# A change to a kernel

A Trainium2 kernel in raw Bass. Each change is traced through the code before it is run; then its result is given, and at the end why.

## The inputs

From the reference program:

~~~python
D_MODEL = 1024
BATCH = 1
SEQ = 256
DEPTH = 2
CONV_WIDTH = D_MODEL // 2
CONV_HEADS = 8
CONV_K = 3
POOL_WIDTH = D_MODEL // 2
POOL_WINDOWS = (2, 4, 8, 16)
POOL_GROUPS = len(POOL_WINDOWS)
POOL_GROUP_DIM = POOL_WIDTH // POOL_GROUPS
MIX_WIDTH = CONV_WIDTH + POOL_WIDTH
IN_COLS = 4 * CONV_WIDTH + 2 * POOL_WIDTH
NORM_EPS = 1e-6
N_MIXERS = 4
HEAD_DIM = 64
Q_BLOCK = 128
D_FF = 2816
EPS = 1e-6
NEG = -1e30
FORCE = 1e9
NSA_HQ = 16
NSA_HKV = 4
CMP_BLOCK = 32
CMP_STRIDE = 16
CMP_HIDDEN = 256
SEL_BLOCK = 64
SEL_TOPK = 16
NSA_WINDOW = 512
NSA_IN = NSA_HQ * HEAD_DIM + 6 * NSA_HKV * HEAD_DIM + 3 * NSA_HQ
DIFF_H = 8
DIFF_IN = 3 * DIFF_H * 2 * HEAD_DIM
GDN_H = 8
GDN_DK = 128
GDN_DV = 128
GDN_CONV = 4
GDN_CHUNK = 64
GDN_QKV = GDN_H * (2 * GDN_DK + GDN_DV)
GDN_IN = GDN_QKV + 2 * GDN_H + GDN_H * GDN_DV
SWA_HQ = 16
SWA_HKV = 4
SWA_WINDOW = 128
SWA_IN = (SWA_HQ + 2 * SWA_HKV) * HEAD_DIM
f32 = jnp.float32
_drawn_inputs = setup_inputs
def setup_inputs(seed=0):
    out = dict(first_inputs(seed))
    for name, value in second_inputs(seed + 1).items():
        if name != "x":
            out[name + "_2"] = value
    return out
def setup_inputs(seed=0):
    import zlib
    import numpy as np
    out = dict(_drawn_inputs(seed))
    spreads = {}
    factors = {'g_post': 2.785,
     'ffn1_norm_2': 5.364,
     'mix_norm_2': 3.338,
     'ffn2_norm_2': 6.351,
     'nsa_q_norm_2': 8.0,
     'nsa_k_norm_2': 8.0,
     'nsa_cmp_pos_2': 8.0,
     'diff_q_norm_2': 5.885,
     'diff_k_norm_2': 7.162,
     'diff_subln_2': 7.621}
    for name, (base, spread) in spreads.items():
        noise = np.random.default_rng([zlib.crc32(name.encode()), seed]).standard_normal(out[name].shape)
        drawn = base * np.exp(spread * noise) if base else spread * noise
        out[name] = __import__('jax').numpy.asarray(drawn.astype(out[name].dtype))
    for name, factor in factors.items():
        out[name] = (out[name] * factor).astype(out[name].dtype)
    return out
~~~

## The kernel

This version passes the check below. Parts that the changes do not touch are left out, as marked.

~~~python
import math
from contextlib import ExitStack
import concourse.bass as bass
from concourse import mybir
from concourse.alu_op_type import AluOpType as ALU
F32 = mybir.dt.float32
F32R = mybir.dt.float32r
I32 = mybir.dt.int32
ACT = mybir.ActivationFunctionType
AX = mybir.AxisListType
P = 128
T = 256
TT = T // P
D = 1024
KD = D // P
# ... lines 16 to 20 left out
DFF = 2816
NPAIR = DFF // 256
DH = 64
HQ = 16
HKV = 4
G = HQ // HKV
CMP_HIDDEN = 256
CMP_TILES = 32 * DH // P
NCMP = T // 16 - 1
# ... lines 30 to 33 left out
RAW = 3
SPL = 3
LEAD = SPL - 1
CH = 2048
CC = 256
A_GPRE, A_GPOST, A_F1, A_MIX, A_F2, A_POOL, A_CONV, A_N = 0, 16, 32, 48, 64, 80, 88, 112
B_BADA, B_POS, B_NQ, B_NK, B_DQ, B_DK, B_SUB, B_N = 0, 48, 80, 81, 84, 85, 86, 87
IN1_ORDER = [8, 9, 0, 1, 4, 5, 10, 11, 6, 7, 2, 3]
DIFF_ORDER = [0, 4, 1, 5, 8, 2, 6, 9, 3, 7, 10, 11]
NHP = DIFF_H // 2
SEED = 0x5F3759DF - 0x400000 - 2 ** 31
# ... lines 45 to 51 stand in the diff
NSA_ORDER = [6, 8, 0, 10, 7, 1, 9, 4, 2, 5, 3]
N_NSA_SQ = 1 + HKV
ENTRY_FFN = {0: 0, 1: 2, 2: 3, 3: 5}
ENTRY_NSA, ENTRY_DIFF = 1, 4
# ... lines 56 to 59 left out
        self.sem, self.n, self.it, self.per = sem, 0, None, 0
# ... lines 61 to 65 left out
        return n if self.it is None else n + self.it * self.per
def stream_items():
    def pair(f):
        return [("pair", f, half) for half in range(2)]
# ... lines 70 to 86 stand in the diff
        if n in GATE_CHUNKS:
            items.append(side.pop(0))
    items += [("w", "out1", 1, c) for c in OUT1_ORDER]
    def ffn(q):
        got = []
        for j in range(NPAIR):
            got += [("w", "fin", q, j, 0), ("w", "fin", q, j, 1)]
            if j:
                got.append(("w", "fout", q, j - 1))
        return got + [("w", "fout", q, NPAIR - 1)]
    items += ffn(0)
    items += [("w", "nsa", c) for c in NSA_ORDER[:10]]
    items += [("w", "cmp", 0, half) for half in range(2)]
    items += [("w", "nsa", NSA_ORDER[10])]
    items += [("w", "cmp", 1, half) for half in range(2)]
    items += [("w", "nsao", c) for c in range(4)]
    items += ffn(1) + ffn(2)
    items += [("w", "diff", c) for c in DIFF_ORDER]
    items += [("w", "diffo", c) for c in range(4)]
    items += ffn(3)
    return items
def two_blocks_kernel(nc, a, out):
    ctx = ExitStack()
    with ctx:
        def sb(name, shape, dt=F32):
            return ctx.enter_context(nc.sbuf_tensor(name, shape, dt))
        def sem(name):
            return ctx.enter_context(nc.semaphore(name))
        x = sb("x", [P, TT, D])
        xn = sb("xn", [P, TT, D])
        proj = sb("proj", [P, 2 * 3072])
        pf = proj[:, :].rearrange("p (k t) -> p k t", t=T)
        raw = sb("raw", [P, RAW, CH])
        whi = sb("whi", [P, SPL, CH], F32R)
        wlo = sb("wlo", [P, SPL, CH], F32R)
        hT = sb("hT", [P, 2, KD, T], F32R)
        hT_hi, hT_lo = hT[:, 0], hT[:, 1]
        sT_hi = sb("sT_hi", [P, KD, T], F32R)
        sT_lo = sb("sT_lo", [P, KD, T], F32R)
# ... lines 126 to 129 left out
        dist = sb("dist", [P, T])
        dist_c = sb("dist_c", [P, TT, NCMP])
        ident = sb("ident", [P, P])
        ones = sb("ones", [P, P])
        colA = sb("colA", [P, A_N])
        colB = sb("colB", [P, B_N])
# ... lines 136 to 140 left out
        cact = sb("cact", [P, KD])
        mod = sb("mod", [P, 24])
        gain1 = sb("gain1", [P, 2, KD])
        shift1 = sb("shift1", [P, 2, KD])
        gate_col = sb("gate_col", [P, KD])
# ... lines 146 to 156 left out
        region = sb("region", [P, 7 * 1024])
        acc_ada = region[:, 0:3072]
        diag = xn[:, 0, :]
        rowsA = region[:, 5120:5120 + P]
# ... lines 161 to 167 stand in the diff
        p0 = proj[:, 16 * T:20 * T].rearrange("p (t n) -> p t n", t=TT)
        z1 = region[:, 6144:7168].rearrange("p (g t) -> p g t", t=T)
        win0 = bias[:, 8:12, :]
        win1 = bias[:, 12:14, :].rearrange("p h n -> p (h n)").rearrange("p (g t) -> p g t", t=P)
        v1 = scratch[:, 0:1024].rearrange("p (g t) -> p g t", t=T)
        silu_a = region[:, 4096:5120].rearrange("p (b n) -> p b n", b=2)
        sact = region[:, 5120:5632]
        h1 = region[:, 5120:7168].rearrange("p (k t) -> p k t", t=T)
        rdiag = xn[:, 0, 0:T]
        rsB = xn[:, 1, 0:T]
        qT = region[:, 0:2048].rearrange("p (h t) -> p h t", t=T)
        kT = region[:, 2048:4096].rearrange("p (h t) -> p h t", t=T)
        sc = region[:, 4096:7168].rearrange("p (b n) -> p b n", b=3)
        pT = scratch.rearrange("p (b n) -> p b n", b=2)
        dsq = pT[:, :, 512:1024]
        cmpR = xn[:, 0, 512:992].rearrange("p (m n) -> p m n", m=CMP_TILES)
# ... lines 184 to 196 left out
        sel = dist[0:HKV * NCMP, 0:240].rearrange("p (f m) -> p f m", f=2)
        vmask = sb("vmask", [8 * NCMP, 8])
        gates = sb("gates", [P, TT, NGATE])
        gatesT = region[0:NGATE, 6144:6144 + T]
# ... lines 201 to 203 left out
        rowsC = cmp_small[0:KD, 0:P]
        otmp = region[:, 6144:6656]
        wtmp = proj[:, wt0:wt0 + 512]
        whi_f, hT_hi_f, sT_hi_f, cmp_hi_f = (v.bitcast(F32) for v in (whi[:, :, :], hT_hi, sT_hi[:, :, :], cmp_hi))
        acc = ctx.enter_context(nc.psum_tensor("acc", [P, 8, 512], F32))
        raw_landed = [sem(f"raw_landed{i}") for i in range(RAW)]
        params_landed = sem("params_landed")
# ... lines 211 to 213 left out
        consts_ready = sem("consts_ready")
# ... lines 215 to 217 left out
        raw_done = sem("raw_done")
# ... lines 219 to 243 left out
        win_ready = sem("win_ready")
        early_landed = sem("early_landed")
        early_ps = sem("early_ps")
        early_cols = sem("early_cols")
# ... lines 248 to 254 stand in the diff
        rows_done = sem("rows_done")
        u_ps = sem("u_ps")
        u_ready = sem("u_ready")
        z_ready = sem("z_ready")
# ... lines 259 to 318 left out
        items = stream_items()
# ... lines 320 to 328 left out
        def source(item):
            if item[0] == "pair":
                f, half = item[1:]
# ... lines 332 to 376 left out
        def gain_at(e):
            return (A_F1, A_MIX, A_F2, A_F1 + KD, A_MIX + KD, A_F2 + KD)[e]
# ... lines 379 to 384 left out
        def transfers(r):
            return 2 if items[r][0] == "pair" else 1
        def landed_value(r, it=0):
            return it * (16 * 6 // RAW) + sum(transfers(q) for q in range(r % RAW, r + 1, RAW)) * 16
        block = ctx.enter_context(nc.Block())
        @block.sync
        def _(sp):
            def load(r):
                if r >= RAW:
                    sp.wait_ge(raw_done, r - RAW + 1)
                src = source(items[r])
                if items[r][0] == "pair":
                    for s in range(2):
                        sp.dma_start(raw_view(r % RAW, src)[:, :, s, :], src[:, :, s, :]).then_inc(raw_landed[r % RAW], 16)
                    return
                sp.dma_start(raw_view(r % RAW, src), src).then_inc(raw_landed[r % RAW], 16)
            def ffn_loads(q, r0):
# ... lines 402 to 405 left out
                with sp.Fori(0, 4) as it:
                    for c in range(6):
                        r, j = r0 + 5 + c, 2 + c // 3
                        sp.wait_ge(raw_done, it * 6 + (r - RAW + 1))
                        if c % 3 < 2:
                            src = w_in_v[:, :, bass.ds(it * (2 * CC) + ((c % 3) * DFF + j * CC), CC)]
                            dst = raw_view(r % RAW, w_in_v[:, :, 0:CC])
                        else:
                            src = w_out_v[:, bass.ds(it * 2 + (j - 1), 1)].rearrange("p c k n -> p (c k) n")
                            dst = raw_view(r % RAW, w_out_v[:, 0])
                        sp.dma_start(dst, src).then_inc(raw_landed[r % RAW], 16)
# ... lines 417 to 419 left out
            while r < len(items):
                if items[r][1] == "fin":
                    ffn_loads(items[r][2], r)
# ... lines 423 to 433 left out
        def _(pool):
            steps = Tally(pool_step)
            def step(ins):
                pool.wait_ge(pool_step, steps.add(ins))
            step(nc.gpsimd.memset(power[:, :], -0.5))
            step(nc.gpsimd.memset(ident[:, :], 0.0))
            step(nc.gpsimd.affine_select(out=ident[:, :], in_=ident[:, :], compare_op=ALU.not_equal, fill=1.0,
                                         base=0, pattern=[[-1, P]], channel_multiplier=1))
# ... lines 442 to 468 stand in the diff
                nc.gpsimd.tensor_tensor(rs[:, at:at + 1], ms[:, at:at + 1], power[:, 0:1], ALU.pow).then_inc(rs_ready, 1)
            def inverse_halves(n, at):
                pool.wait_ge(ss_ready, n + 1)
# ... lines 472 to 477 left out
            def inverse_x(e):
                for tt in range(TT):
# ... lines 480 to 482 left out
                    step(nc.gpsimd.tensor_tensor(rsx[:, tt:tt + 1], mean, power[:, 0:1], ALU.pow))
                    step(nc.gpsimd.tensor_scalar(rsx[:, 2 + tt:3 + tt], rsx[:, tt:tt + 1], 0.5, None, ALU.mult))
                    if e not in (ENTRY_NSA, ENTRY_DIFF):
# ... lines 486 to 495 stand in the diff
                    step(nc.gpsimd.memset(m, 1.0 / w))
                    step(nc.gpsimd.affine_select(out=m, in_=m, compare_op=ALU.is_ge, fill=0.0, base=0,
                                                 pattern=[[1, T]], channel_multiplier=-1))
                    step(nc.gpsimd.affine_select(out=m, in_=m, compare_op=ALU.is_ge, fill=0.0, base=w - 1,
                                                 pattern=[[-1, T]], channel_multiplier=1))
                    step(nc.gpsimd.tensor_tensor(win1[:, g, :], m[:, 0:P], ident[:, :], ALU.subtract))
            def count_windows():
                pool.wait_ge(colsd_ready, 1)
                for g in range(4):
                    m = win0[:, g, :]
                    step(nc.gpsimd.tensor_tensor(m[:, 0:16], m[:, 0:16], count_fix[:, g, :], ALU.mult))
# ... lines 507 to 512 stand in the diff
            pool.dma_start(w2[:, :, :, :], a["nsa_cmp_w2_2"][0].rearrange("v (k p) d -> p v k d", p=P))\
               .then_inc(wsmall_landed, 16)
            pool.dma_start(lam[:, :, :], a["diff_lambda_2"][0].partition_broadcast(P)).then_inc(wsmall_landed, 16)
            count_windows()
            for n, at in enumerate((2, 0, 3, 1)):
# ... lines 518 to 522 left out
            for h in range(HQ):
                slope = 2.0 ** (-0.5 * (h + 1))
                step(nc.gpsimd.tensor_scalar(bias[:, h, :], dist[:, :], -slope, None, ALU.mult))
                step(nc.gpsimd.affine_select(out=bias[:, h, :], in_=bias[:, h, :], compare_op=ALU.is_ge,
                                             fill=NEG, base=P, pattern=[[-1, T]], channel_multiplier=1))
                step(nc.gpsimd.tensor_scalar(bias_c[:, :, h, :], dist_c[:, :, :], -slope, None, ALU.mult))
                step(nc.gpsimd.affine_select(out=bias_c[:, :, h, :], in_=bias_c[:, :, h, :], compare_op=ALU.is_ge,
                                             fill=NEG, base=-31, pattern=[[P, TT], [-16, NCMP]],
                                             channel_multiplier=1))
            step(nc.gpsimd.memset(kblk[:, :, :], 0.0))
            step(nc.gpsimd.memset(sel[:, :, :], 0.0))
            for f in range(2):
                v = sel[:, f, :].rearrange("p (j g n) -> p j g n", j=2, g=G)
                step(nc.gpsimd.affine_select(out=v, in_=v, compare_op=ALU.not_equal, fill=1.0, base=-2 * NCMP * f,
                                             pattern=[[-NCMP, 2], [0, G], [-1, NCMP]], channel_multiplier=1))
            step(nc.gpsimd.memset(vmask[:, :], 1.0))
            step(nc.gpsimd.affine_select(out=vmask[:, :], in_=vmask[:, :], compare_op=ALU.is_ge, fill=0.0, base=0,
                                         pattern=[[-NCMP, 8]], channel_multiplier=1))
            step(nc.gpsimd.affine_select(out=vmask[:, :], in_=vmask[:, :], compare_op=ALU.is_ge, fill=0.0,
                                         base=NCMP - 1, pattern=[[NCMP, 8]], channel_multiplier=-1))
            step(nc.gpsimd.memset(dist_c[:, :, :], 1.0))
            nc.gpsimd.affine_select(out=dist_c[:, :, :], in_=dist_c[:, :, :], compare_op=ALU.is_ge, fill=0.0,
                                    base=-31, pattern=[[P, TT], [-16, NCMP]],
                                    channel_multiplier=1).then_inc(bias_ready, 1)
# ... lines 547 to 625 left out
        def _(act):
            steps = Tally(act_step)
            def step(ins):
                act.wait_ge(act_step, steps.value(steps.add(ins)))
# ... lines 630 to 635 left out
            def split_hi(w, it=0, n=CH):
                r = w_raw[w]
                act.wait_ge(raw_landed[r % RAW], landed_value(r, it))
                if w >= SPL:
                    act.wait_ge(chunk_used, it * 6 + (w - SPL + 1))
                nc.scalar.activation(whi[:, w % SPL, 0:n], raw[:, r % RAW, 0:n], ACT.Copy).then_inc(hi_ready, 1)
            def split_to(w):
                while split_at[0] <= min(w, NW - 1):
                    split_hi(split_at[0], n=size(items[w_raw[split_at[0]]]))
                    split_at[0] += 1
            def sumsq_block(tt):
# ... lines 647 to 649 left out
                act.sem_inc(ss_ready, 1)
            def sumsq_tile(e, tt):
# ... lines 652 to 654 left out
                act.sem_inc(ss_ready, 1)
# ... lines 656 to 666 left out
            def to_features(l, tt=None, hf=None):
                b = turn_base(l, 1)
                for kt in range(KD) if hf is None else range(4 * hf, 4 * hf + 4):
# ... lines 670 to 672 left out
                    if tt is None:
                        src = acc[:, kt // 4:kt // 4 + b + 1:b, ks]
                        dst = h1[:, kt, :].rearrange("p (t n) -> p t n", t=TT)
                    else:
                        src, dst = acc[:, b * tt + kt // 4, ks], h1[:, kt, tt * P:(tt + 1) * P]
                    nc.scalar.activation(dst, src, ACT.Identity, bias=shift1[:, l, kt:kt + 1],
                                         scale=gain1[:, l, kt:kt + 1]).then_inc(feat_hi, 1)
            def ffn(q):
# ... lines 681 to 694 left out
                def silu_tokens():
# ... lines 696 to 702 left out
                    act.sem_inc(scaled, 1)
                    act.sem_inc(silu_ready, 1)
# ... lines 705 to 752 left out
            nc.scalar.activation(cact[:, :], acc[:, 7, 0:KD], ACT.Silu).then_inc(cact_ready, 1)
            nc.scalar.activation(lam_s[:, 7:8], acc[:, 7, 0:1], ACT.Copy).then_inc(silu_ready, 1)
            def square_x(tt):
                step(nc.scalar.activation(scratch[:, tt * D:(tt + 1) * D], x[:, tt, :], ACT.Square,
                                          scale=D ** -0.5, accum_out=stat[:, tt:tt + 1]))
                act.sem_inc(ss_ready, 1)
# ... lines 759 to 773 left out
            def evict_cols(n, bank):
                c = COLS1[n][0]
# ... lines 776 to 783 left out
            def taps(l):
                act.wait_ge(z_ready, l + 1)
                tap = A_CONV + 12 * l + 8
# ... lines 787 to 789 left out
            def gate_diag(l):
                act.wait_ge(gate_col_ready, l + 1)
                for kt in range(KD):
# ... lines 793 to 801 left out
            square_x(1)
            act.wait_ge(rs_ready, 1)
            nc.scalar.activation(xn[:, 0, :], x[:, 0, :], ACT.Copy, scale=rs[:, 0:1]).then_inc(xn0_ready, 1)
            for hf in range(2):
                act.wait_ge(turned, 1 + hf)
                nc.scalar.activation(turn_bank(xT, 0, hf), acc[:, hf, :].rearrange("p (k t) -> p k t", t=P), ACT.Copy)\
                  .then_inc(xT0_ready, 1)
            features(0)
            split_to(0)
            split_to(1)
            features(1)
            split_to(2)
            split_to(3)
            features(2)
            split_to(4)
# ... lines 817 to 825 stand in the diff
            evict_cols(0, 7)
            pool_rows(0)
            split_to(b0 + 3)
            evict_cols(1, 6)
            split_to(b0 + 4)
            evict_cols(2, 0)
            split_to(b0 + 5)
            evict_cols(3, 1)
            gate_diag(0)
            split_to(b0 + 6)
# ... lines 836 to 839 left out
            split_to(b0 + 7)
            gate_row_out(0)
            evict_cols(5, 3)
            for l in range(2):
# ... lines 844 to 850 left out
                for n, c in enumerate(IN1_ORDER):
# ... lines 852 to 873 left out
                for c in OUT1_ORDER[:3 if l else 2]:
                    split_to(w_at[("out1", l, c)] + LEAD)
                for tt in range(TT):
# ... lines 877 to 882 left out
                    act.sem_inc(ss_ready, 1)
# ... lines 884 to 890 left out
            def square_y(tt, nh):
# ... lines 892 to 896 left out
                act.sem_inc(ss_ready if nh else y_squared, 1)
# ... lines 898 to 923 left out
            def square_k():
                act.wait_ge(proj_ready, 24 + 2)
                src = pj[:, :, 1536:2560].rearrange("p t (b n) -> p t b n", b=2)[:, :, :, 0:256]
                nc.scalar.activation(xn[:, :, 512:1024].rearrange("p t (b n) -> p t b n", b=2), src, ACT.Square)\
                  .then_inc(qsq_ready, 1)
            def square_q(h):
                act.wait_ge(proj_ready, 24 + NSA_ORDER.index(h) + 1)
# ... lines 931 to 980 left out
            def cmpk_square():
# ... lines 982 to 984 left out
                act.sem_inc(cmpk_sq, 1)
            def copy_kblk():
                act.wait_ge(kcn_ps, 1)
                act.wait_ge(bias_ready, 1)
                for e in range(2):
                    half = slice(e * DH, (e + 1) * DH)
                    nc.scalar.activation(kblk[half, :, e * NCMP:(e + 1) * NCMP],
                                         acc[half, 4, 384:384 + HKV * NCMP].rearrange("p (h n) -> p h n", h=HKV),
                                         ACT.Copy, scale=colB[half, B_NK:B_NK + 1]).then_inc(cmp_sb, 1)
# ... lines 994 to 1207 left out
        def _(dve):
            steps = Tally(dve_step)
            def step(ins):
                dve.wait_ge(dve_step, steps.value(steps.add(ins)))
            raw_at = [0]
            def split_lo(r, n, w, it=0):
                dve.wait_ge(hi_ready, it * 6 + (w + 1))
                nc.vector.tensor_tensor(wlo[:, w % SPL, 0:n], raw[:, r % RAW, 0:n], whi_f[:, w % SPL, 0:n],
                                        ALU.subtract).then_inc(raw_done, 1)
# ... lines 1217 to 1221 left out
            def accumulate_ada(r, kind, l, c):
                dve.wait_ge(raw_landed[r % RAW], landed_value(r))
                if kind == "ada":
                    add_row(acc_ada[:, 0:2 * D], raw[:, r % RAW, :], c).then_inc(raw_done, 1)
                else:
# ... lines 1227 to 1230 left out
                    add_row(dst, raw[:, r % RAW, D:2 * D], 2 * c + 1).then_inc(raw_done, 1)
                dve.wait_ge(raw_done, r + 1)
                if (kind, c) == ("gate", 3) or (kind, l, c) == ("ada", 1, KD - 1):
                    dve.sem_inc(ada_ready, 1)
# ... lines 1235 to 1285 left out
            def ffn(q):
# ... lines 1287 to 1338 left out
                raw_at[0] = r0 + 29 + LEAD
# ... lines 1340 to 1344 left out
            def ada_chunks(n):
                for _ in range(n):
                    accumulate_ada(raw_at[0], *items[raw_at[0]])
                    raw_at[0] += 1
            def row_lo(n):
                for _ in range(n):
# ... lines 1351 to 1363 stand in the diff
                    r = raw_at[0]
                    dve.wait_ge(raw_landed[r % RAW], landed_value(r))
                    for k in range(4):
                        ins = add_row(dst, raw[:, r % RAW, k * 512:(k + 1) * 512].rearrange("p (s n) -> p s n", s=2),
                                      4 * half + k)
                        if k < 3:
                            step(ins)
                    ins.then_inc(raw_done, 1)
                    raw_at[0] += 1
                    dve.wait_ge(raw_done, raw_at[0])
                dve.sem_inc(pair_sums, 1)
            def pair_modulation(f):
                dve.wait_ge(pair_ps, f + 1)
# ... lines 1377 to 1383 left out
                dve.sem_inc(pair_ready, 1)
# ... lines 1385 to 1390 left out
            dve.wait_ge(consts_ready, 1)
            step(nc.vector.reciprocal(pos1[:, :], pos1[:, :]))
            for g, w in enumerate(WINDOWS):
                step(nc.vector.tensor_scalar(count_fix[:, g, :], pos1[:, :], float(w), 1.0, ALU.mult, ALU.max))
            dve.sem_inc(colsd_ready, 1)
            dve.wait_ge(early_ps, 1)
            steps.add(nc.vector.tensor_copy(colA[:, 0:A_GPOST], acc[:, 7, 16:32]))
            step(nc.vector.tensor_copy(colB[:, 0:B_POS], acc[:, 7, 32:32 + B_POS]))
            dve.sem_inc(early_cols, 1)
            dve.wait_ge(cact_ready, 1)
            dve.wait_ge(rs_ready, 2)
            nc.vector.tensor_scalar(xn[:, 1, :], x[:, 1, :], rs[:, 1:2], None, ALU.mult).then_inc(xn_ready, 1)
            for hf in range(2):
# ... lines 1404 to 1414 stand in the diff
            features_lo(1)
            add_pair(2)
            row_lo(1)
            pair_modulation(2)
            row_lo(1)
            features_lo(2)
            add_pair(3)
            row_lo(1)
            pair_modulation(3)
            features_lo(3)
            row_lo(2)
            dve.wait_ge(cols_ready, 1)
            steps.add(nc.vector.tensor_copy(colA[:, A_GPOST:A_N], acc[:, 7, 128 + A_GPOST:128 + A_N]))
            step(nc.vector.tensor_copy(colB[:, B_POS:B_N], acc[:, 7, 256 + B_POS:256 + B_N]))
            nc.vector.memset(otmp[:, 0:1], 0.0).then_inc(gated, 1)
            nc.vector.memset(otmp[:, 1:2], 0.0).then_inc(scaled, 1)
            step(nc.vector.tensor_scalar(gq[:, 0:1], colB[:, B_NQ:B_NQ + 1], DH ** -0.5, None, ALU.mult))
            step(nc.vector.tensor_scalar(gq[:, 1:2], colB[:, B_DQ:B_DQ + 1], DH ** -0.5, None, ALU.mult))
            step(nc.vector.tensor_scalar(gsub[:, :], colB[:, B_SUB:B_SUB + 1], 1.0 - LAM_INIT, None, ALU.mult))
            dve.sem_inc(colsd_ready, 1)
            def modulation(l, part):
                dve.wait_ge(mod_ps, 2 * l + part)
                if part == 0:
# ... lines 1438 to 1442 left out
                    dve.sem_inc(diag_ready, 1)
                else:
                    step(nc.vector.tensor_tensor(mod[:, 16:24], acc[:, 4, 16:24],
                                                 colB[:, 24 * l + 16:24 * l + 24], ALU.add))
                    nc.vector.tensor_tensor(gate_col[:, :], mod[:, 16:24],
                                            colA[:, A_GPOST + 8 * l:A_GPOST + 8 * l + 8], ALU.mult)\
                      .then_inc(gate_col_ready, 1)
                    dve.sem_inc(diag_ready, 2)
# ... lines 1451 to 1454 left out
            def pooled_y(l):
                dve.wait_ge(mixed_ps, l + 1)
                for g in range(4):
                    step(nc.vector.scalar_tensor_tensor(
                        out=y1[:, 4 + g, :], in0=acc[:, 6 + g // 2, (g % 2) * T:(g % 2) * T + T],
                        scalar=colA[:, A_POOL + 4 * l + g:A_POOL + 4 * l + g + 1], in1=pf[:, 20 + g, :],
                        op0=ALU.mult, op1=ALU.mult))
                    if g % 2:
                        dve.sem_inc(y_ready, 1)
# ... lines 1464 to 1469 left out
            def convolve(l):
                tap = A_CONV + 12 * l
# ... lines 1472 to 1478 left out
            for l in range(2):
                if l == 0:
                    b0 = w_at[("in1", 0, COLS1[0][0])]
# ... lines 1482 to 1496 left out
                else:
                    for tt in range(TT):
                        for hf in range(2):
                            if (tt, hf) == (0, 1):
                                normalise(1, 6)
                            dve.wait_ge(feat_hi, KD + KD * tt + 4 * hf + 4)
# ... lines 1503 to 1579 left out
            def combine(p):
# ... lines 1581 to 1583 left out
                if s[0] == "cmp":
                    half, tt = s[1:]
# ... lines 1586 to 1597 left out
                rv = rw[:, 0:4]
# ... lines 1599 to 1674 left out
            def build_cmp(kv, r):
                dve.wait_ge(kc_ps, 2 * kv + r + 1)
                for e in range(2):
                    half = slice(e * DH, (e + 1) * DH)
# ... lines 1679 to 1686 left out
                cols = slice(2 * NCMP * r, 2 * NCMP * (r + 1))
# ... lines 1688 to 1696 left out
            def gates_ready():
# ... lines 1698 to 1700 left out
                dve.sem_inc(gexp_ready, 1)
# ... lines 1702 to 1818 left out
            def evict_k(hp):
                dve.wait_ge(qk_turned, 2 * hp + 2)
                nc.vector.tensor_scalar(kT[:, 2 * hp:2 * hp + 2, :], acc[:, 3, :].rearrange("p (h t) -> p h t", h=2),
                                        colB[:, B_DK:B_DK + 1], None, ALU.mult).then_inc(qk_dve, 1)
# ... lines 1823 to 1933 left out
        def _(pe):
# ... lines 1935 to 1956 left out
            def chunk_ready(w, it=0):
                pe.wait_ge(raw_done, it * 6 + (w_raw[w] + 1))
# ... lines 1959 to 1986 left out
            def pooled_pair(l):
                w = w_at[("in1", l, IN1_ORDER[0])]
                b0, b1 = pair_bank(l, 0), pair_bank(l, 1)
# ... lines 1990 to 1992 left out
                for tt in range(TT):
                    for hf in range(2):
                        kts = range(4 * hf, 4 * hf + 4)
                        pe.wait_ge(feat_ready, KD + 2 * tt + hf + 1)
# ... lines 1997 to 2005 left out
                tokens_part(w + 1, ob[:, 1, :], 1, range(KD), high=False).then_inc(chunk_used, 1)
# ... lines 2007 to 2019 left out
            def token_half(w, bank, tt, n=CC, entry=None):
# ... lines 2021 to 2025 left out
                for kt in range(KD):
# ... lines 2027 to 2032 left out
                    ins = nc.tensor.matmul(o, hT_lo[:, kt, ts], hi[:, kt, :], start=False, stop=kt == KD - 1)
                if tt == 1:
                    ins.then_inc(chunk_used, 1)
            def out_chunk(w, kts, start, stop):
                s = w % SPL
                hi = whi[:, s, :].rearrange("p (k n) -> p k n", k=2)
                lo = wlo[:, s, :].rearrange("p (k n) -> p k n", k=2)
# ... lines 2040 to 2052 left out
            def out_pair(w_a, kts_a, ready_a, w_b, kts_b, ready_b, entry=None, tile_first=False):
                def part(w, kts, tt, nh):
                    hi = whi[:, w % SPL, :].rearrange("p (k n) -> p k n", k=2)
                    lo = wlo[:, w % SPL, :].rearrange("p (k n) -> p k n", k=2)
# ... lines 2057 to 2080 left out
            pe.wait_ge(consts_ready, 3)
            pe.wait_ge(c_landed, 16)
            nc.tensor.transpose(acc[:, 7, 0:KD], rowsC[:, :], ident[0:KD, 0:KD]).then_inc(c_ps, 1)
            pe.wait_ge(early_landed, 32)
            pe.wait_ge(silu_ready, 1)
            nc.tensor.transpose(acc[:, 7, 16:32], rowsA[0:A_GPOST, :], ident[0:A_GPOST, 0:A_GPOST])
            nc.tensor.transpose(acc[:, 7, 32:32 + B_POS], rowsB[0:B_POS, :], ident[0:B_POS, 0:B_POS]).then_inc(early_ps, 1)
            def turn_params():
                pe.wait_ge(params_landed, 16 * N_PARAMS)
# ... lines 2090 to 2113 stand in the diff
                                           start=True, stop=True)
                ins.then_inc(pair_ps, 1)
            def row_high(kt, low):
                w = w_at[("row", kt)]
                hi = whi[:, w % SPL, 0:ROWN]
                src = hT_lo if low else hT_hi
                if low:
                    pe.wait_ge(feat_ready, kt + 1)
                else:
                    pe.wait_ge(feat_hi, kt + 1)
                    pe.wait_ge(hi_ready, w + 1)
                for tt in range(TT):
                    nc.tensor.matmul(acc[:, 4 + tt, :], src[:, kt, tt * P:(tt + 1) * P], hi[:, CW:2 * CW],
                                     start=kt == 0 and not low, stop=False)
                for c, b in ROW_GATES:
                    for ft in range(2):
                        at = (c - 6) * CC + ft * P
                        nc.tensor.matmul(acc[:, b, ft * T:(ft + 1) * T], hi[:, at:at + P], src[:, kt, :],
                                         start=False, stop=False)
            def row_low(kt):
                w = w_at[("row", kt)]
                lo = wlo[:, w % SPL, 0:ROWN]
# ... lines 2136 to 2145 left out
            def row_last(kt):
                w = w_at[("row", kt)]
                hi, lo = whi[:, w % SPL, 0:ROWN], wlo[:, w % SPL, 0:ROWN]
# ... lines 2149 to 2164 left out
                pe.sem_inc(chunk_used, 1)
# ... lines 2166 to 2179 left out
            def spread_gate(l):
                pe.wait_ge(gdiag_ready, l + 1)
                for nh in range(2):
                    ins = nc.tensor.matmul(acc[:, 4 + nh, :], ones[:, :], diag[:, nh * 512:(nh + 1) * 512],
                                           start=True, stop=True)
                ins.then_inc(gate_ps, 1)
            def sum_modulation(l, part):
                pe.wait_ge(ada_ready, 2 * l + part)
                b = 4 if part else 3
                for j in (range(0, 16) if part == 0 else range(16, 24)):
                    ins = nc.tensor.matmul(acc[:, b, j:j + 1], acc_ada[:, j * P:(j + 1) * P], ones[:, 0:1],
                                           start=True, stop=True)
                ins.then_inc(mod_ps, 1)
            def clear_gates():
# ... lines 2194 to 2213 stand in the diff
            row_low(2)
            row_high(3, False)
            sum_pair(2)
            row_high(3, True)
            row_low(3)
            row_high(4, False)
# ... lines 2220 to 2228 stand in the diff
            row_last(7)
            def cols1(n):
                c, bank = COLS1[n]
                chunk_ready(w_at[("in1", 0, c)])
# ... lines 2233 to 2248 left out
            for l in range(2):
# ... lines 2250 to 2252 left out
                for n, c in enumerate(IN1_ORDER):
# ... lines 2254 to 2270 left out
                for n, c in enumerate(OUT1_ORDER[:2]):
                    w = w_at[("out1", l, c)]
# ... lines 2273 to 2275 left out
                c, d = OUT1_ORDER[2:]
                out_pair(w_at[("out1", l, c)], [2 * c, 2 * c + 1], (s_ready, n_s + 3),
                         w_at[("out1", l, d)], [2 * d, 2 * d + 1], (s_ready, n_s + 4),
# ... lines 2279 to 2282 left out
            def ffn(q, n_s):
                e = ENTRY_FFN[q]
                w0 = w_at[("fin", q, 0, 0)]
                def in_chunk(j, half, it=0):
                    w = w0 + pair_at(j) + half
                    chunk_ready(w, it)
                    pe.wait_ge(gated if half else scaled, it * 2 + (NPAIR * q + j + 1))
                    cols_by_both(w, 2 * half)
# ... lines 2291 to 2418 left out
            def turn_kc(kv, r):
                pe.wait_ge(proj_ready, 24 + NSA_ORDER.index(4 + kv) + 1)
# ... lines 2421 to 2430 left out
            def nsa_scores(p):
                s = nsa_steps[p]
                n = nk(s)
                if s[0] == "cmp":
# ... lines 2435 to 2437 left out
                    for p4 in range(4):
                        pair = 4 * s[1] + p4
# ... lines 2440 to 2449 left out
                for m in range(4):
                    tt, h = s[2], 4 * s[1] + m
                    e, slot = m % 2, m // 2
                    half = slice(e * DH, (e + 1) * DH)
# ... lines 2454 to 2706 left out
            def diff_scores(hp, tt):
# ... lines 2708 to 2712 left out
                for h in range(2):
                    for e in range(2):
                        half = slice(e * DH, (e + 1) * DH)
# ... lines 2716 to 2841 left out
N_PARAMS = 16
# ... lines 2843 to 2863 left out
~~~

## The check

Each version is built for the chip and then run in the instruction-level simulator with its race detector on. The run must end, and the outputs must be finite and agree with the reference within bounds. A version can fail by a data race, a semaphore race, a deadlock, NaN or inf, wrong values, a read of memory that it has not written, or a refusal by the build. The simulator fills memory that was never written with NaN and refuses most reads of bytes that still belong to an earlier tile.

## Change 1, to the kernel above

~~~diff
--- before.py
+++ after.py
@@ -45,7 +45,6 @@
 OUT1_ORDER = [2, 3, 0, 1]
 GATE_CHUNKS = (2, 3, 4, 5)
 NPAIRS = KD // 2
-PE_PAIRS = 2
 ROW0, ROWN = 3 * CW, 3 * CW
 ROW_GATES = ((6, 0), (7, 1), (10, 2), (11, 3))
 COLS1 = ((0, 7), (1, 6), (4, 0), (5, 1), (2, 2), (3, 3))
@@ -70,17 +69,12 @@
     def rows(*kts):
         return [("w", "row", kt) for kt in kts]
     items = pair(0) + rows(0) + pair(1) + rows(1, 2) + pair(2) + rows(3, 4) + pair(3) + rows(5, 6, 7)
-    side = {0: [("gate", 0, 1)], 1: [("gate", 0, 2)], 2: [("gate", 0, 3)], 3: [("ada", 1, 1)], 4: [("ada", 1, 2)]}
-    items.append(("gate", 0, 0))
-    for n, (c, _) in enumerate(COLS1):
-        items.append(("w", "in1", 0, c))
-        if n == 0:
-            items.append(("ada", 1, 0))
-        items += side.get(n, [])
-    for n, c in enumerate(OUT1_ORDER):
-        items.append(("w", "out1", 0, c))
-        items += {0: [("ada", 1, 3)], 1: [("ada", 1, 4), ("ada", 1, 5)], 2: [("ada", 1, 6)],
-                  3: [("ada", 1, 7)]}[n]
+    cols = [("w", "in1", 0, c) for c, _ in COLS1]
+    outs = [("w", "out1", 0, c) for c in OUT1_ORDER]
+    gate = [("gate", 0, c) for c in range(4)]
+    ada = [("ada", 1, kt) for kt in range(KD)]
+    items += cols[0:2] + gate[0:2] + cols[2:3] + gate[2:4] + cols[3:4] + ada[0:2] + cols[4:5] + ada[2:4] + cols[5:6]
+    items += ada[4:6] + outs[0:1] + ada[6:7] + outs[1:2] + ada[7:8] + outs[2:4]
     side = [("gate", 1, c) for c in range(4)]
     for n, c in enumerate(IN1_ORDER):
         items.append(("w", "in1", 1, c))
@@ -161,7 +155,7 @@
         rowsB = region[:, 5120 + P:5120 + 2 * P]
         y1 = region[:, 3072:5120].rearrange("p (k t) -> p k t", t=T)
         acc_pair = region[:, 0:2 * 512].rearrange("p (f s n) -> p f s n", f=2, s=2)
-        zeros = region[:, 2048:2048 + P]
+        zeros = wlo[:, SPL - 1, 0:512]
         xT = region[:, 3072:5120].rearrange("p (k t) -> p k t", t=T)
         h_pair = region[:, 6144:7168].rearrange("p (f k t) -> p f k t", f=2, k=2)
         pooled = region[:, 5120:6144].rearrange("p (g t) -> p g t", t=T)
@@ -248,7 +242,6 @@
         xT_ready = sem("xT_ready")
         xT0_ready = sem("xT0_ready")
         xn0_ready = sem("xn0_ready")
-        pair_used = sem("pair_used")
         pair_sums = sem("pair_sums")
         pair_ps = sem("pair_ps")
         pair_ready = sem("pair_ready")
@@ -442,27 +435,7 @@
             nc.gpsimd.iota(pos1[:, :], pattern=[[1, 16]], base=1, channel_multiplier=0,
                            allow_small_or_imprecise_dtypes=True).then_inc(consts_ready, 1)
             nc.gpsimd.memset(ones[:, :], 1.0).then_inc(consts_ready, 1)
-            nc.gpsimd.memset(zeros[:, :], 0.0).then_inc(consts_ready, 1)
-            for at, name in ((A_GPOST, "g_post"), (A_F1, "ffn1_norm_2"), (A_MIX, "mix_norm_2"),
-                             (A_F2, "ffn2_norm_2")):
-                pool.dma_start(rowsA[at:at + 16, :], a[name].rearrange("l (k p) -> (l k) p", p=P))\
-                    .then_inc(params_landed, 16)
-            pool.dma_start(rowsA[A_POOL:A_CONV, :], a["pool_scale"].rearrange("l (k p) -> (l k) p", p=P))\
-               .then_inc(params_landed, 16)
-            pool.dma_start(rowsA[A_CONV:A_N, :], a["w_conv"].rearrange("l j (k p) -> (l j k) p", p=P))\
-               .then_inc(params_landed, 16)
-            pool.dma_start(rowsB[B_POS:B_NQ, :], a["nsa_cmp_pos_2"][0].rearrange("v (m j) d -> (v m) (j d)", j=2))\
-               .then_inc(params_landed, 16)
-            n_params = 7
-            for c in range(2):
-                for at, name, n in ((B_NQ, "nsa_q_norm_2", 1), (B_NK, "nsa_k_norm_2", 3), (B_DQ, "diff_q_norm_2", 1),
-                                    (B_DK, "diff_k_norm_2", 1)):
-                    src = a[name][0] if n == 3 else a[name]
-                    pool.dma_start(rowsB[at:at + n, c * DH:(c + 1) * DH], src).then_inc(params_landed, 16)
-                    n_params += 1
-            pool.dma_start(rowsB[B_SUB:B_N, :], a["diff_subln_2"]).then_inc(params_landed, 16)
-            n_params += 1
-            assert n_params == N_PARAMS
+            nc.gpsimd.memset(zeros.bitcast(F32), 0.0).then_inc(consts_ready, 1)
             def inverse_col(n, at):
                 pool.wait_ge(ss_ready, n + 1)
                 step(nc.gpsimd.tensor_scalar(ms[:, at:at + 1], stat[:, at:at + 1], EPS, None, ALU.add))
@@ -486,10 +459,6 @@
                         step(nc.gpsimd.tensor_scalar(rdiag[:, tt * P:(tt + 1) * P], ident[:, :], rsx[:, tt:tt + 1],
                                                      None, ALU.mult))
                     pool.sem_inc(rs_ready, 1)
-            step(nc.gpsimd.iota(dist[:, :], pattern=[[-1, T]], base=P, channel_multiplier=1,
-                                allow_small_or_imprecise_dtypes=True))
-            step(nc.gpsimd.iota(dist_c[:, :, :], pattern=[[P, TT], [-16, NCMP]], base=-31, channel_multiplier=1,
-                                allow_small_or_imprecise_dtypes=True))
             def windows():
                 for g, w in enumerate(WINDOWS):
                     m = win0[:, g, :]
@@ -507,6 +476,30 @@
                     step(nc.gpsimd.tensor_tensor(m[:, 0:P], m[:, 0:P], ident[:, :], ALU.subtract))
                 pool.sem_inc(win_ready, 1)
             inverse_rms(0)
+            for at, name in ((A_GPOST, "g_post"), (A_F1, "ffn1_norm_2"), (A_MIX, "mix_norm_2"),
+                             (A_F2, "ffn2_norm_2")):
+                pool.dma_start(rowsA[at:at + 16, :], a[name].rearrange("l (k p) -> (l k) p", p=P))\
+                    .then_inc(params_landed, 16)
+            pool.dma_start(rowsA[A_POOL:A_CONV, :], a["pool_scale"].rearrange("l (k p) -> (l k) p", p=P))\
+               .then_inc(params_landed, 16)
+            pool.dma_start(rowsA[A_CONV:A_N, :], a["w_conv"].rearrange("l j (k p) -> (l j k) p", p=P))\
+               .then_inc(params_landed, 16)
+            pool.dma_start(rowsB[B_POS:B_NQ, :], a["nsa_cmp_pos_2"][0].rearrange("v (m j) d -> (v m) (j d)", j=2))\
+               .then_inc(params_landed, 16)
+            n_params = 7
+            for c in range(2):
+                for at, name, n in ((B_NQ, "nsa_q_norm_2", 1), (B_NK, "nsa_k_norm_2", 3), (B_DQ, "diff_q_norm_2", 1),
+                                    (B_DK, "diff_k_norm_2", 1)):
+                    src = a[name][0] if n == 3 else a[name]
+                    pool.dma_start(rowsB[at:at + n, c * DH:(c + 1) * DH], src).then_inc(params_landed, 16)
+                    n_params += 1
+            pool.dma_start(rowsB[B_SUB:B_N, :], a["diff_subln_2"]).then_inc(params_landed, 16)
+            n_params += 1
+            assert n_params == N_PARAMS
+            step(nc.gpsimd.iota(dist[:, :], pattern=[[-1, T]], base=P, channel_multiplier=1,
+                                allow_small_or_imprecise_dtypes=True))
+            step(nc.gpsimd.iota(dist_c[:, :, :], pattern=[[P, TT], [-16, NCMP]], base=-31, channel_multiplier=1,
+                                allow_small_or_imprecise_dtypes=True))
             windows()
             pool.wait_ge(raw_done, 2 * NPAIRS + KD)
             pool.dma_start(wpool[:, :, :, :], a["w_pool"].rearrange("l g c d -> c l g d")).then_inc(wsmall_landed, 16)
@@ -817,9 +810,10 @@
             split_to(5)
             features(3)
             b0 = w_at[("in1", 0, COLS1[0][0])]
-            split_to(b0 + 1)
+            split_to(b0)
             act.wait_ge(rows_done, 1)
             nc.scalar.activation(p0[:, :, :], acc[:, 4:6, :], ACT.Copy).then_inc(proj_ready, 2)
+            split_to(b0 + 1)
             for c, b in ROW_GATES:
                 evict_row_gates(c, b)
             split_to(b0 + 2)
@@ -1351,13 +1345,6 @@
                     r = raw_at[0]
                     split_lo(r, ROWN, w_raw.index(r))
                     raw_at[0] += 1
-            def pass_pair():
-                for _ in range(2):
-                    if raw_at[0]:
-                        dve.wait_ge(raw_done, raw_at[0])
-                    raw_at[0] += 1
-                    dve.wait_ge(pair_used, raw_at[0] if raw_at[0] < 3 else raw_at[0] - 1)
-                    dve.sem_inc(raw_done, 1)
             def add_pair(f):
                 dst = acc_pair[:, f % 2, :, :]
                 for half in range(2):
@@ -1404,11 +1391,11 @@
                 dve.wait_ge(turned, 3 + hf)
                 nc.vector.tensor_copy(turn_bank(xT, 1, hf), acc[:, 2 + hf, :].rearrange("p (k t) -> p k t", t=P))\
                   .then_inc(xT_ready, 1)
-            pass_pair()
+            add_pair(0)
+            row_lo(1)
             pair_modulation(0)
             features_lo(0)
-            row_lo(1)
-            pass_pair()
+            add_pair(1)
             row_lo(1)
             pair_modulation(1)
             row_lo(1)
@@ -2090,24 +2077,8 @@
                 pe.wait_ge(early_cols, 1)
                 nc.tensor.transpose(acc[:, 7, 128:128 + A_N], rowsA[0:A_N, :], ident[0:A_N, 0:A_N])
                 nc.tensor.transpose(acc[:, 7, 256:256 + B_N], rowsB[0:B_N, :], ident[0:B_N, 0:B_N]).then_inc(cols_ready, 1)
-            def pair_product(f, half):
-                r = items.index(("pair", f, half))
-                pe.wait_ge(raw_landed[r % RAW], landed_value(r))
-                rv = raw[:, r % RAW, :].rearrange("p (k s n) -> p k s n", k=4, s=2)
-                if half == 0:
-                    nc.tensor.matmul(acc[:, 6, 4 * f:4 * f + 4], zeros[:, :], ones[:, 0:4], start=True, stop=False)
-                for j in range(4):
-                    for k in range(4):
-                        kt = 4 * half + k
-                        ins = nc.tensor.matmul(acc[:, 6, 4 * f + j:4 * f + j + 1],
-                                               rv[:, k, j // 2, (j % 2) * P:(j % 2 + 1) * P], cact[:, kt:kt + 1],
-                                               start=False, stop=j == 3 and kt == KD - 1)
-                ins.then_inc(pair_used, 1)
-                if half:
-                    pe.wait_ge(pair_used, 2 * f + 2)
-                    pe.sem_inc(pair_ps, 1)
             def sum_pair(f):
-                pe.wait_ge(pair_sums, f - PE_PAIRS + 1)
+                pe.wait_ge(pair_sums, f + 1)
                 for j in range(4):
                     ins = nc.tensor.matmul(acc[:, 6, 4 * f + j:4 * f + j + 1],
                                            acc_pair[:, f % 2, j // 2, (j % 2) * P:(j % 2 + 1) * P], ones[:, 0:1],
@@ -2194,20 +2165,21 @@
                 pe.wait_ge(xT_ready, 2)
                 pe.wait_ge(xT0_ready, 2)
                 for _, b in ROW_GATES:
-                    nc.tensor.matmul(acc[:, b, :], zeros[:, :], xn[:, 1, 0:512], start=True, stop=False)
-            pair_product(0, 0)
+                    nc.tensor.matmul(acc[:, b, :], zeros[:, 0:P], zeros[:, :], start=True, stop=False)
+            def keep_clock(n):
+                for _ in range(n):
+                    nc.tensor.matmul(acc[:, 5, :], ones[:, :], xn[:, 1, 0:512], start=True, stop=True)
             turn(0, 0)
             turn(0, 1)
-            pair_product(0, 1)
             clear_gates()
+            sum_pair(0)
+            keep_clock(1)
             row_high(0, False)
             row_high(0, True)
-            pair_product(1, 0)
             row_low(0)
-            pair_product(1, 1)
-            turn_params()
             row_high(1, False)
             row_high(1, True)
+            sum_pair(1)
             row_low(1)
             row_high(2, False)
             row_high(2, True)
@@ -2220,9 +2192,10 @@
             row_high(4, True)
             row_low(4)
             row_high(5, False)
+            row_high(5, True)
             sum_pair(3)
-            row_high(5, True)
             row_low(5)
+            turn_params()
             row_high(6, False)
             row_high(6, True)
             row_low(6)
~~~

### Trace

1. The hunks in order.
 - `PE_PAIRS` goes.
 - `stream_items` reorders the items after the eight rows (layer-0 in1, gate, ada, out1).
 - `zeros` moves from `region[:, 2048:2176]` to `wlo[:, 2, 0:512]`, F32R.
 - `pair_used` goes.
 - Pool: `zeros` is cleared through a bitcast; parameter DMAs and the `dist` iotas move behind `inverse_rms(0)`.
 - ACT: the split of b0+1 moves behind the `p0` copy.
 - DVE: `pass_pair` goes. Pairs 0 and 1 use `add_pair`, and `row_lo(1)` for w=0 moves ahead of `pair_modulation(0)`.
 - PE: `pair_product` goes and `sum_pair` waits for `f + 1`. `clear_gates` reads only `zeros`, `keep_clock` writes bank 5, and `turn_params` and `sum_pair(3)` move.

2. Stream positions. Items are pair0 at r=0,1; row0 at r=2; pair1 at 3,4; rows 1,2 at 5,6; pair2 at 7,8; rows 3,4 at 9,10; pair3 at 11,12; rows 5 to 7 at 13 to 15. The DVE consumes `add_pair(0)` 0,1; `row_lo` 2; `add_pair(1)` 3,4; `row_lo` 5; `row_lo` 6; `add_pair(2)` 7,8; 9; 10; `add_pair(3)` 11,12; 13; 14,15. The indices match. Each `add_pair` half waits `raw_done >= raw_at`, and each item gives one increment, so counts agree: 2 after pair 0, 3 after row 0, 5 after pair 1.

3. Is `zeros` safe in wlo slot 2? The Pool writes it before the third `consts_ready` increment. The printed increments (iota, ones, zeros) stay three, and the PE waits `consts_ready` 3. The first split into that slot is w=2. In DVE order it follows `pair_modulation(1)`, which waits `pair_ps >= 2`. `sum_pair(1)` gives that after `clear_gates` in PE order. The Trainium skill's TensorE page says MATMULs start and complete in program order. The overwrite is therefore behind the read.

4. Are the operands of `clear_gates` legal? Stationary is `[128,128]` and moving is `[128,512]`, both F32R, and the output is one full bank of 512 fp32. The memset goes through an F32 view; zero has the same bits in either. Whether the builder objects to an F32 writer for an F32R operand is not printed. Nothing here shows a refusal.

5. Does `keep_clock` harm bank 5? It writes `acc[:, 5, :]` with `start=True`, after `sum_pair(0)` and before `row_high(0, False)`. That row starts tt=1 in bank 5 with `start=kt == 0 and not low`, hence True, and overwrites. The ACT reads banks 4:6 only after `rows_done`. It reads `xn[:, 1]`, already complete before `xT_ready` 2. No conflict.

6. Bank 6 and `acc_pair`. `sum_pair(f)` waits `pair_sums >= f+1`; each `add_pair` adds one, so values run 1, 2, 3, 4. `add_pair(2)` rewrites buffer 0 after `pair_modulation(1)` saw `pair_ps` 2, so `sum_pair(0)` is done. `sum_pair(1)` writes bank 6 only after `add_pair(1)`, which follows `pair_modulation(0)` on the DVE, so the reader is finished. `start=True` per column clears bits and not data, and each column is a closed sum. Values survive.

7. The first DVE trip with its ACT partner. The DVE now runs `add_pair(0)`, `row_lo(1)`, `pair_modulation(0)`, `features_lo(0)`. `row_lo(1)` takes r=2, w=0, and `split_lo` does `dve.wait_ge(hi_ready, it * 6 + (w + 1))`, so it waits `hi_ready >= 1`. Who gives that first increment? `split_hi(0)` on ACT, called by `split_to(0)`.

8. The ACT order is printed and unchanged: `xn0_ready` copy, two `turn_bank(xT, 0, hf)` copies, `features(0)`, `split_to(0)`, `split_to(1)`, `features(1)`, `split_to(2)`, `split_to(3)`, `features(2)`. So `hi_ready` 1 comes only after `features(0)` has been passed on the ACT queue.

9. What holds `features(0)`? Its body is left out. `pair_modulation(f)` ends in `dve.sem_inc(pair_ready, 1)`, and the DVE itself needs no such semaphore for `features_lo`. The features are x scaled and shifted by the modulation of pair f, as `to_features` does with `gain1` and `shift1`, and the ACT writes the high part (`feat_hi`). The consumer of `pair_ready` is then `features(f)`, needing value f+1. For f=0 the value 1 is given by `pair_modulation(0)`, which sits behind `row_lo(1)` on the DVE.

10. Could something give an earlier split? An earlier hidden `split_to(0)` would make the printed one do nothing. The printed placement right behind `features(0)` argues against that, and the old DVE order, w=0 after `features_lo(0)`, matches it. The ring closes: DVE waits `hi_ready` 1, ACT waits `pair_ready` 1, and `pair_ready` stands behind the DVE wait. The PE stalls at `row_high(0, False)` on `feat_hi`. Loads stop at the slot of r=2.

11. Do other pairs have it? Pair 1: w=1 precedes `pair_modulation(1)`, and ACT has `split_to(1)` before `features(1)`. Pair 2: w=3 precedes `pair_modulation(2)`, with `split_to(3)` before `features(2)`; that split needs `chunk_used` 1 from row 0 on the PE, ahead of anything for pair 2. Pair 3: w=5 precedes it, with `split_to(5)` before `features(3)`; it needs `chunk_used` 3, and row 2 on the PE needs only pair 1's features. Only the first trip closes a ring.

12. The remaining hunks. Moved parameter DMAs still precede the unchanged `params_landed` wait in `turn_params`, and `cols_ready` is awaited by the DVE after w=7. The split for w=7 needs `chunk_used` 5, from row 4 on the PE, so `turn_params` after `row_low(5)` is reachable. `acc_ada` columns 0:2048 receive ada only after pair 3 is used. The DVE lines that take the reordered gate and ada items are left out, so their match cannot be checked.

13. Weighing. Slot 2, bank 5, bank 6 and the counts hold. The ring of steps 7 to 10 involves two in-order queues and no timing, so it is met on every schedule at the first row chunk, before any output. It rests on the hidden body of `features` waiting for `pair_ready`, which the purpose of that semaphore supports. The forecast is a hang.

Verdict before the run: it deadlocks (chance of passing: 9 in 100).

### Result

The version deadlocked.

~~~text
DeadlockException: Deadlock detected!
simulate(): machine quiescent with 9 timeline(s) still parked — deadlock:
  Core 0: DVE waits for ACT, ACT waits for DVE.
  The program has branches, so an instruction said to be still to come may never run.
  Core 0: DVE is stuck at I-2562 (TensorTensor, kernel.py:1209): hi_ready (Sem110) is 0 and must be >= 1. ACT I-1121 (Activation, kernel.py:634) would add 1, but comes 5 instructions after I-1113, where ACT is stuck; 128 more instructions would add to it.
  Core 0: ACT is stuck at I-1113 (EventSemaphore, just before kernel.py:761): pair_ready (Sem146) is 0 and must be >= 1. DVE I-2569 (EventSemaphore, just before kernel.py:1376) would add 1, but comes 4 instructions after I-2562, where DVE is stuck; 3 more instructions would add to it.
  Core 0: PL is stuck at I-663 (DMACopy, kernel.py:505): raw_done (Sem111) is 2 and must be >= 16. DVE I-2562 (TensorTensor, kernel.py:1209) would add 1, but DVE is stuck at it; 150 more instructions would add to it.
  Core 0: PE is stuck at I-4388 (EventSemaphore, just before kernel.py:2097): feat_hi (Sem134) is 0 and must be >= 1. ACT I-1116 (Activation, kernel.py:763) would add 1, but comes 2 instructions after I-1113, where ACT is stuck; 23 more instructions would add to it.
  Core 0: SP is stuck at I-65 (DMACopy, kernel.py:393): raw_done (Sem111) is 2 and must be >= 3. DVE
~~~

## Trying a fix

Steps 7 to 10 found this ring: DVE I-2562 waits for hi_ready 1, ACT I-1113 for pair_ready 1. The repair is to supply the split of w=0 ahead of features(0). Moving split_to(0) keeps the change's DVE order, and r=2 is loaded without a raw_done wait.

~~~diff
--- before.py
+++ after.py
@@ -800,6 +800,6 @@
                 nc.scalar.activation(turn_bank(xT, 0, hf), acc[:, hf, :].rearrange("p (k t) -> p k t", t=P), ACT.Copy)\
                   .then_inc(xT0_ready, 1)
+            split_to(0)
             features(0)
-            split_to(0)
             split_to(1)
             features(1)
~~~

The split of w=0 needs only the first load of slot 2, so hi_ready 1 arrives before ACT waits for pair_ready 1, and the DVE can reach pair_modulation(0). Slot 0 of whi is fresh and the count of hi_ready is unchanged. The main risk is a second fault hidden until now: the left-out DVE lines must take the reordered gate and ada items in stream order. That keeps the chance well short of certain. Chance of passing: 72 in 100.

The patched version passed the check.

The run confirms that the patched version ends with right values in the simulator; it was not run on a chip. The patch cures the ring and keeps the change's DVE order. It now puts `features(0)` behind the landing of r=2 on the ACT queue, but the change's DVE order requires that already, since `pair_modulation(0)` stands behind `row_lo(1)`. Putting `row_lo(1)` behind `pair_modulation(0)` is another place to mend, which would undo that line of the change. No run tested any other hunk alone.

## Why change 1 failed

The deciding rule comes from the code: each queue is in order, so two engines deadlock when each waits for an increment that stands behind the other's wait. Before the change the ACT order up to `features(3)` was the same, but the DVE ran `row_lo(1)` only after `pair_modulation(0)` and `features_lo(0)`. A chip would hang too (not run); the Trainium skill's page on debugging hangs names unsatisfiable semaphore waits as a cause.

The trace in hindsight. The forecast was right, by the real cause. Steps 7 to 10 decided it, and they hold.

Steps 9 and 10 rested on the left-out body of `features` and on left-out ACT lines; the message settles both. It also bears out the PE stall and the stopped load: r=5 shares slot 2 with r=2. Step 4's doubt about the builder is settled, since the program reached simulation. Step 11's clearance of pairs 1 to 3 agrees with the repair, which moves only `split_to(0)`. Step 12 left open whether the DVE takes the reordered gate and ada items in stream order; the patched version ran to its end with right values, so it does.

To carry over. When a consumer step is moved ahead of a step that releases another engine, find the producer of each semaphore the moved step waits on, and check that it does not stand, on its own in-order queue, behind a wait that needs that later release, directly or through another engine. Do this for the first trip on its own, because here later trips already had the split ahead of `features`.
